# A change to a kernel

A Trainium2 kernel in Tile. Each change is traced through the code before it is run; then its result is given, and at the end why.

## The inputs

From the reference program:

~~~python
D_MODEL = 1024
BATCH = 1
SEQ = 1024
DEPTH = 1
HEAD_DIM = 64
N_HEADS_A = 4
N_HEADS_C = 4
N_HEADS_D = 4
CONV_CH = 4 * HEAD_DIM
CONV_K = 3
MIX_WIDTH = (N_HEADS_A + N_HEADS_C + N_HEADS_D) * HEAD_DIM + CONV_CH
N_GROUPS = MIX_WIDTH // HEAD_DIM
BLOCK = 128
CMP_LEN = 32
CMP_STRIDE = 16
CMP_HIDDEN = 256
SEL_BLOCK = 64
N_SELECT = 16
NSA_WINDOW = 512
N_NSA_BRANCH = 3
DILATED_CONFIGS = ((128, 1), (512, 4), (2048, 16))
D_FF = -(-(8 * D_MODEL) // (3 * 256)) * 256
A_COLS = N_HEADS_A * HEAD_DIM + 6 * HEAD_DIM + N_NSA_BRANCH * N_HEADS_A
IN_COLS = A_COLS + 3 * CONV_CH + 3 * N_HEADS_C * HEAD_DIM + 3 * N_HEADS_D * HEAD_DIM
NEG_INF = -1e30
FORCE_SCORE = 1e6
RMS_EPS = 1e-6
kernel_name = 'hybrid_nsa_conv_stickbreak_dilated'
_drawn_inputs = setup_inputs
def setup_inputs(seed: int = 0) -> dict:
    key = jax.random.key(seed)
    ks = jax.random.split(key, 23)
    L = DEPTH
    hd = HEAD_DIM
    def nrm(k, shape, scale):
        return jax.random.normal(k, shape, jnp.float32) * scale
    def gain(k, shape):
        return 1.0 + 0.02 * jax.random.normal(k, shape, jnp.float32)
    return {
        'x': nrm(ks[0], (BATCH, SEQ, D_MODEL), 1.0),
        'g_mix': gain(ks[1], (L, D_MODEL)),
        'w_in': nrm(ks[2], (L, D_MODEL, IN_COLS), D_MODEL ** -0.5),
        'b_gate': nrm(ks[3], (L, N_NSA_BRANCH * N_HEADS_A), 0.1),
        'g_q_nsa': gain(ks[4], (L, hd)),
        'g_k_cmp': gain(ks[5], (L, hd)),
        'g_k_slc': gain(ks[6], (L, hd)),
        'g_k_win': gain(ks[7], (L, hd)),
        'pe_k_cmp': nrm(ks[8], (L, CMP_LEN, hd), 0.1),
        'pe_v_cmp': nrm(ks[9], (L, CMP_LEN, hd), 0.1),
        'w1_k_cmp': nrm(ks[10], (L, CMP_LEN * hd, CMP_HIDDEN), (CMP_LEN * hd) ** -0.5),
        'w2_k_cmp': nrm(ks[11], (L, CMP_HIDDEN, hd), CMP_HIDDEN ** -0.5),
        'w1_v_cmp': nrm(ks[12], (L, CMP_LEN * hd, CMP_HIDDEN), (CMP_LEN * hd) ** -0.5),
        'w2_v_cmp': nrm(ks[13], (L, CMP_HIDDEN, hd), CMP_HIDDEN ** -0.5),
        'conv_w': nrm(ks[14], (L, CONV_K, CONV_CH), CONV_K ** -0.5),
        'g_q_dil': gain(ks[15], (L, hd)),
        'g_k_dil': gain(ks[16], (L, hd)),
        'g_out': gain(ks[17], (L, MIX_WIDTH)),
        'w_out': nrm(ks[18], (L, MIX_WIDTH, D_MODEL), MIX_WIDTH ** -0.5),
        'g_ffn': gain(ks[19], (L, D_MODEL)),
        'w_gate': nrm(ks[20], (L, D_MODEL, D_FF), D_MODEL ** -0.5),
        'w_up': nrm(ks[21], (L, D_MODEL, D_FF), D_MODEL ** -0.5),
        'w_down': nrm(ks[22], (L, D_FF, D_MODEL), D_FF ** -0.5),
    }
def setup_inputs(seed=0):
    import zlib
    import numpy as np
    out = dict(_drawn_inputs(seed))
    spreads = {}
    factors = {'b_gate': 2.952,
     'g_q_nsa': 8.0,
     'g_k_cmp': 8.0,
     'g_k_slc': 8.0,
     'g_k_win': 8.0,
     'pe_k_cmp': 6.846,
     'g_q_dil': 8.0,
     'g_k_dil': 7.491,
     'g_out': 3.803,
     'g_ffn': 5.057}
    for name, (base, spread) in spreads.items():
        noise = np.random.default_rng([zlib.crc32(name.encode()), seed]).standard_normal(out[name].shape)
        drawn = base * np.exp(spread * noise) if base else spread * noise
        out[name] = jnp.asarray(drawn.astype(out[name].dtype))
    for name, factor in factors.items():
        out[name] = (out[name] * factor).astype(out[name].dtype)
    return out
~~~

## The kernel

This version passes the check below. Parts that the changes do not touch are left out, as marked.

~~~python
import math
from contextlib import ExitStack
import concourse.bass as bass
import concourse.tile as tile
from concourse import mybir
from concourse._compat import with_exitstack
from concourse.masks import make_identity
F32 = mybir.dt.float32
F32R = mybir.dt.float32r
AF = mybir.ActivationFunctionType
OP = mybir.AluOpType
PSUM = bass.MemoryType.PSUM
DRAM = bass.MemoryType.DRAM
T = 1024
D = 1024
NT = T // 128
KT = D // 128
HD = 64
NF = 22
NBLK = 63
EPS = 1e-6
BIG = 1e30
GELU_C = 2.0 * math.sqrt(2.0 / math.pi)
@with_exitstack
def hybrid(ctx, tc, x, gmix, wa1, wa2, wkv, wcv, wd, wc, bgate, gcols, pe, w1, w2,
           convw, gout, wout, gffn, wgate, wup, wdown, c_wa, c_wsp, c_wd, c_wc, c_ind, out):
    nc = tc.nc
    cst = ctx.enter_context(tc.tile_pool(name="cst", bufs=1))
    xp_ = ExitStack()
    xp = xp_.enter_context(tc.tile_pool(name="xp", bufs=1, reuse_waits="tile"))
    wq_ = ExitStack()
    main = wq_.enter_context(tc.tile_pool(name="wp", bufs=1, side="right", reuse_waits="tile"))
    smq = wq_.enter_context(tc.tile_pool(name="smq", bufs=1, side="right", reuse_waits="tile"))
    pp_ = ExitStack()
    ppr = pp_.enter_context(tc.tile_pool(name="ppr", bufs=1, space=PSUM, reuse_waits="tile"))
    dram = ctx.enter_context(tc.tile_pool(name="dram", bufs=1, space=DRAM))
    mixd = dram.tile([8, 128, T], F32, name="mixd")
    nc.scalar.preload_act_table_set("natural_log_exp_and_others")
    ident = cst.tile([128, 128], F32, name="ident")
    make_identity(nc, ident)
    gcol = cst.tile([128, 6], F32, name="gcol")
    gsc = cst.tile([128, 6], F32, name="gsc")
    go = cst.tile([128, KT], F32, name="go")
    cvw = cst.tile([128, 2, 3], F32, name="cvw")
    pet = cst.tile([128, 2, 16], F32, name="pet")
    bgt = cst.tile([128, 12], F32, name="bgt")
    ind = cst.tile([128, 1], F32, name="ind")
    half = cst.tile([128, 16], F32, name="half")
    nc.vector.memset(half, -0.5)
    epst = cst.tile([128, 1], F32, name="epst")
    nc.vector.memset(epst, EPS)
    one1 = cst.tile([128, 1], F32, name="one1")
    nc.vector.memset(one1, 1.0)
    blk1 = cst.tile([128, 128], F32, name="blk1")
# ... lines 55 to 57 left out
    gates = cst.tile([128, NT, 12], F32, name="gates")
    wct = cst.tile([128, 4, 120], F32, name="wct")
    def rsq(dst, ss, n, inv):
        m = sm.tile([128, 16], F32, tag="rsqm", bufs=4, name="rsqm")
        nc.vector.tensor_scalar(m[:, :n], ss, inv, EPS, op0=OP.mult, op1=OP.add)
        nc.gpsimd.tensor_tensor(dst, m[:, :n], half[:, :n], op=OP.pow)
    def f(ap):
        return ap.bitcast(F32)
    def split(dst_hi, dst_lo, raw, eng=None):
        if eng is nc.gpsimd:
            nc.gpsimd.tensor_copy(dst_hi, raw)
        else:
            nc.scalar.activation(dst_hi, raw, AF.Copy)
        nc.gpsimd.tensor_tensor(dst_lo, raw, f(dst_hi), op=OP.subtract)
    WS = 536
    def whl(name):
        return main.tile([128, WS], F32R, tag="whl", bufs=12, name=name)
    def wraw():
        return main.tile([128, WS], F32, tag="raw", bufs=3, name="raw")
    def urgent(fn):
        def g(*a, **k):
            with tc.high_priority():
                return fn(*a, **k)
        return g
    def load_w(src, n, groups, eng=None):
        if isinstance(groups, int):
            groups = [(k, groups) for k in range(0, KT, groups)]
        res = {}
        for k0, kp in groups:
            m = kp * n
            raw = wraw()
            nc.sync.dma_start(raw[:, :m].rearrange("p (k n) -> p k n", n=n), src[:, k0:k0 + kp, :])
            hi, lo = whl("whi"), whl("wlo")
            split(hi[:, :m], lo[:, :m], raw[:, :m], eng)
            for k in range(kp):
                c = slice(k * n, (k + 1) * n)
                res[k0 + k] = (hi[:, c], lo[:, c])
        return res
    att = ExitStack()
    sm = att.enter_context(tc.tile_pool(name="sm", bufs=1, reuse_waits="tile"))
    pat = pp_.enter_context(tc.tile_pool(name="pat", bufs=1, space=PSUM, reuse_waits="tile"))
    def Stile():
        return smq.tile([128, 1024], F32, tag="QK", bufs=10, name="St")
    def S2(name="S"):
        return sm.tile([128, 512], F32, tag="S2", bufs=10, name=name)
    def Ttile():
        return pat.tile([128, 512], F32, tag="T", bufs=2, name="Tp")
    def SPt():
        return pat.tile([128, 512], F32, tag="SP", bufs=3, name="SPp")
    def Ot():
        return pat.tile([128, 512], F32, tag="O", bufs=1, name="Op")
    def PRt():
        return ppr.tile([128, 512], F32, tag="PR", bufs=2, name="PRp")
    XH = xp.tile([128, KT, T], F32R, tag="X", bufs=2, name="XH")
    XL = xp.tile([128, KT, T], F32R, tag="X", bufs=2, name="XL")
    def normed_rows(src, gbc, tmp):
        ss = sm_small.tile([128, 4], F32, tag="ss", bufs=4, name="ss")
        n = D // len(src)
        for i, s in enumerate(src):
            nc.scalar.activation(tmp[:, i * n:(i + 1) * n], s, AF.Square, accum_out=ss[:, i:i + 1])
        if len(src) == 2:
            nc.vector.tensor_tensor(ss[:, 0:1], ss[:, 0:1], ss[:, 1:2], op=OP.add)
        m = sm_small.tile([128, 2], F32, tag="ssm", bufs=4, name="ssm")
        nc.vector.tensor_scalar(m[:, 0:1], ss[:, 0:1], 1.0 / D, EPS, op0=OP.mult, op1=OP.add)
        nc.gpsimd.tensor_tensor(ss[:, 2:3], m[:, 0:1], half[:, 0:1], op=OP.pow)
        for i, s in enumerate(src):
            c = slice(i * n, (i + 1) * n)
            nc.vector.scalar_tensor_tensor(tmp[:, c], s, ss[:, 2:3], gbc[:, c], op0=OP.mult, op1=OP.mult)
    def norm_transpose(src, gbc, t, H, L, tmp, tpool):
        normed_rows([src], gbc, tmp)
        for j in range(2):
            tp = tpool()
            for i in range(4):
                k = 4 * j + i
                nc.tensor.transpose(tp[:, i * 128:(i + 1) * 128], tmp[:, k * 128:(k + 1) * 128], ident)
            tv = tp.rearrange("p (k n) -> p k n", n=128)
            hv = H[:, 4 * j:4 * j + 4, t * 128:(t + 1) * 128]
            nc.scalar.activation(hv, tv, AF.Copy)
            nc.vector.tensor_tensor(L[:, 4 * j:4 * j + 4, t * 128:(t + 1) * 128], tv, f(hv), op=OP.subtract)
    sm_small = cst
    xts = []
    gbc = smq.tile([128, T], F32, tag="QK", bufs=10, name="gbc")
    wA2 = {}
    wraws = []
    for t in range(NT):
        xt = smq.tile([128, T], F32, tag="QK", bufs=10, name="xt")
        nc.sync.dma_start(xt, x[t * 128:(t + 1) * 128, :])
        xts.append(xt)
        if t == 0:
            nc.sync.dma_start(gbc, bass.AP(tensor=gmix.tensor, offset=gmix.offset, ap=[[0, 128], [1, D]]))
        if t < 2:
            wr = sm.tile([128, 2 * T], F32, tag="V", bufs=2, name="wr")
            nc.sync.dma_start(wr[:, :4 * 268].rearrange("p (k n) -> p k n", n=268), wa2[:, 4 * t:4 * t + 4, :])
            wraws.append(wr)
    for dst, src in ((bgt, bgate), (gcol, gcols), (ind, c_ind)):
        nc.sync.dma_start(dst, src)
    nc.vector.tensor_copy(gsc, gcol)
    nc.vector.tensor_scalar(gsc[:, 0:1], gcol[:, 0:1], -1.0 / 8.0, None, op0=OP.mult)
    nc.vector.tensor_scalar(gsc[:, 4:5], gcol[:, 4:5], -1.0 / 8.0, None, op0=OP.mult)
    for k0 in range(0, KT, 2):
        hi, lo = whl("whi"), whl("wlo")
        split(hi, lo, wraws[k0 // 4][:, (k0 % 4) * 268:(k0 % 4 + 2) * 268])
        for k in range(2):
            c = slice(k * 268, (k + 1) * 268)
            wA2[k0 + k] = (hi[:, c], lo[:, c])
    wKV = {}
    for k0 in (0, 4):
        raw = S2("kvr")
        nc.sync.dma_start(raw.rearrange("p (k n) -> p k n", n=128), wkv[:, k0:k0 + 4, :])
        kvt = [sm.tile([128, 512], F32R, tag="S2", bufs=10, name="kv") for _ in range(2)]
        split(kvt[0], kvt[1], raw)
        for k in range(4):
            wKV[k0 + k] = tuple(z[:, k * 128:(k + 1) * 128] for z in kvt)
    for t in range(NT):
        tmp = sm.tile([128, T], F32, tag="W", bufs=2, name="xn")
        norm_transpose(xts[t], gbc, t, XH, XL, tmp, Ttile)
    def mm3(ps, a, b, first, last):
        nc.tensor.matmul(ps, a[0], b[0], start=first, stop=False)
        nc.tensor.matmul(ps, a[0], b[1], start=False, stop=False)
        nc.tensor.matmul(ps, a[1], b[0], start=False, stop=last)
    pend = []
    def tick(n=1):
        for e in list(pend):
            e[0] -= n
            if e[0] <= 0:
                pend.remove(e)
                e[1]()
    def proj_tok(w, n, evac):
        for t in range(NT):
            tick()
            ps = PRt()
            c = slice(t * 128, (t + 1) * 128)
            for k in range(KT):
                mm3(ps[:, :n], (XH[:, k, c], XL[:, k, c]), w[k], k == 0, k == KT - 1)
            with tc.high_priority():
                evac(t, ps)
    def proj_T(w, evac):
        for h in range(2):
            tick()
            ps = PRt()
            c = slice(h * 512, (h + 1) * 512)
            for k in range(KT):
                mm3(ps, w[k], (XH[:, k, c], XL[:, k, c]), k == 0, k == KT - 1)
            with tc.high_priority():
                evac(h, ps)
    def qktile(name):
        return (smq.tile([128, T], F32R, tag="QK", bufs=10, name=name + "h"),
                smq.tile([128, T], F32R, tag="QK", bufs=10, name=name + "l"))
    def vtile(name):
        return sm.tile([128, NT, 2, 128], F32R, tag="V", bufs=2, name=name)
    def v_evac(V, t, src):
        hv = V[:, t, :, 0:64]
        nc.scalar.activation(hv, src, AF.Copy)
        nc.vector.tensor_tensor(V[:, t, :, 64:128], src, f(hv), op=OP.subtract)
    def tk2(name):
        return sm.tile([128, 512], F32, tag="tk", bufs=4, name=name)
    def heads_norm(raw, nh, dst_view, src_view, r_view):
        sq = tk2("sq")
        nc.scalar.activation(sq[:, :nh * 64], raw, AF.Square)
        ss = sm.tile([128, 16], F32, tag="hss", bufs=4, name="hss")
        nc.vector.tensor_reduce(ss[:, :nh], sq[:, :nh * 64].rearrange("p (h d) -> p h d", d=64),
                                axis=mybir.AxisListType.X, op=OP.add)
        rsq(ss[:, 8:8 + nh], ss[:, :nh], nh, 1.0 / HD)
        nc.vector.tensor_tensor(dst_view, src_view, r_view(ss[:, 8:8 + nh]), op=OP.mult)
    @urgent
    def hi_lo(dst, c, src, sc):
        nc.scalar.activation(dst[0][:, c], src, AF.Copy, scale=sc)
        nc.vector.scalar_tensor_tensor(dst[1][:, c], src, sc, f(dst[0][:, c]), op0=OP.mult, op1=OP.subtract)
    class Pairs:
        def __init__(self, dests):
            self.dests = dests
            self.pend = []
        def add(self, t, tile_):
            self.pend.append((t, tile_))
            if len(self.pend) < 2:
                return
            grp, self.pend = self.pend, []
            pend.append([3, lambda: self.flush(grp)])
        def flush(self, grp):
            t0 = grp[0][0]
            for i, (dst, sc) in enumerate(self.dests):
                tp = PRt()
                for j in range(4):
                    s = grp[j // 2][1]
                    o = j % 2 * 256 + i * 128
                    nc.tensor.transpose(tp[:, j * 128:(j + 1) * 128], s[:, o:o + 128], ident)
                hi_lo(dst, slice(t0 * 128, (t0 + 4) * 128), tp, sc)
    def bc(ap, n):
        return ap[:, :, None].to_broadcast([128, ap.shape[1], n])
    def normed(pr):
        hold = {}
        def ev(t, ps):
            if t % 2 == 0:
                hold["raw"] = tk2("raw")
            raw = hold["raw"]
            c = slice(t % 2 * 256, t % 2 * 256 + 256)
            nc.scalar.activation(raw[:, c], ps[:, :256], AF.Copy)
            if t % 2:
                rv = raw.rearrange("p (h d) -> p h d", d=64)
                heads_norm(raw, 8, rv, rv, lambda r: bc(r, 64))
                pr.add(t - 1, raw)
        return ev
    def v_T(V):
        def ev(h, ps):
            raw = tk2("vraw")
            nc.scalar.activation(raw, ps, AF.Copy)
            tp = PRt()
            for j in range(4):
                nc.tensor.transpose(tp[:, j * 128:(j + 1) * 128], raw[:, j * 128:(j + 1) * 128], ident)
            tv = tp.rearrange("p (t h d) -> p t h d", h=2, d=64)
            hv = V[:, 4 * h:4 * h + 4, :, 0:64]
            nc.scalar.activation(hv, tv, AF.Copy)
            nc.vector.tensor_tensor(V[:, 4 * h:4 * h + 4, :, 64:128], tv, f(hv), op=OP.subtract)
        return ev
    load_u = urgent(load_w)
    def proj_dil(hp):
        Q, K, V = qktile("dq"), qktile("dk"), vtile("VD")
        proj_tok(load_u(wd[hp][:, :, 0:256], 256, 2), 256, normed(Pairs([(Q, gsc[:, 4:5]), (K, gsc[:, 5:6])])))
        proj_T(load_u(wd[hp][:, :, 256:384], 128, 4), v_T(V))
        return Q, K, V
    def proj_stick(hp):
        Q, K, V = qktile("cq"), qktile("ck"), vtile("VC")
        for i, (dst, sc) in enumerate(((Q, 0.125), (K, 1.0))):
            proj_T(load_u(wc[hp][:, :, 128 * i:128 * i + 128], 128, 4),
                   lambda h, ps: hi_lo(dst, slice(h * 512, (h + 1) * 512), ps, sc))
        proj_T(load_u(wc[hp][:, :, 256:384], 128, 4), v_T(V))
        return Q, K, V
    ks, kw = qktile("ks"), qktile("kw")
    q01, q23 = qktile("q01"), qktile("q23")
    VA = vtile("VA")
    prk = Pairs([(ks, gsc[:, 2:3]), (kw, gsc[:, 3:4])])
    kraw = {}
    def ev_a2(t, ps):
        if t % 2 == 0:
            kraw["r"] = tk2("rawk")
        raw = kraw["r"]
        nc.scalar.activation(raw[:, t % 2 * 128:t % 2 * 128 + 128], ps[:, :128], AF.Copy)
        v_evac(VA, t, ps[:, 128:256].rearrange("p (h d) -> p h d", d=64))
        g = sm.tile([128, 12], F32, tag="gt", bufs=2, name="gt")
# ... lines 297 to 311 left out
    for dst, src in ((pet, pe), (wct, c_wc), (go, gout), (cvw, convw)):
        nc.sync.dma_start(dst, src)
    KK, VV = Stile(), Stile()
    def ev_kv(h, ps):
        o = h * 512
        for r0, dst in ((0, KK), (64, VV)):
            src = ps[r0:r0 + 64, :]
            nc.scalar.activation(dst[0:64, o:o + 512], src, AF.Copy)
            if h == 0:
                nc.vector.tensor_copy(dst[64:128, 0:496], src[:, 16:512])
            else:
                nc.vector.tensor_copy(dst[64:128, 496:1008], src)
    proj_T(wKV, ev_kv)
    kcT = cst.tile([128, 64], F32, name="kcT")
    vcHL = cst.tile([64, 128], F32R, name="vcHL")
    for z, src in ((0, KK), (1, VV)):
        BL = Stile()
        bv = BL[:, :16 * 63].rearrange("p (l n) -> p l n", n=63)
        sv = bass.AP(tensor=src.tensor, offset=src.offset, ap=[src.ap[0], [1, 16], [16, 63]])
        nc.vector.tensor_tensor(bv, sv, pet[:, z, :, None].to_broadcast([128, 16, 63]), op=OP.add)
        ps = [SPt(), SPt()]
# ... lines 333 to 350 left out
        w2t = sm.tile([128, 512], F32, tag="S2", bufs=10, name="w2t")
# ... lines 352 to 356 left out
        if z == 0:
            kc = sm.tile([128, 512], F32, tag="S2", bufs=10, name="kc")
            ss = sm.tile([128, 16], F32, tag="hss", bufs=4, name="hss")
# ... lines 360 to 371 left out
    proj_tok(load_w(wa1, 256, 2), 256, normed(Pairs([(q01, gsc[:, 0:1]), (q23, gsc[:, 0:1])])))
    def qk_pair(Q, K, qt, c0, n):
        ps = [SPt(), SPt()]
        qc = slice(qt * 128, (qt + 1) * 128)
        kc_ = slice(c0, c0 + n)
        for i, (a, b) in enumerate(((0, 0), (0, 1), (1, 0))):
            for h in range(2):
                r = slice(h * 64, (h + 1) * 64)
                nc.tensor.matmul(ps[h][:, :n], Q[a][r, qc], K[b][r, kc_], start=i == 0, stop=i == 2)
        return ps
    def chunks(j0, L):
        res = []
        c = j0
        while c < L:
            w = min(512, L - c)
            res.append((c, w, max(256, w)))
            c += w
        return res
    def reduce_min(S, ps, W, mm, first):
        nc.vector.tensor_tensor_reduce(S, ps, W, op0=OP.add, op1=OP.min, scale=1.0,
                                       scalar=3e38 if first else mm, accum_out=mm)
    def evac_T(tp, ranges, zero=None):
        ph = sm.tile([128, 512], F32R, tag="pth", bufs=2, name="pth")
        pl = sm.tile([128, 512], F32R, tag="ptl", bufs=2, name="ptl")
        for rows, c0, c1 in ranges:
            nc.scalar.activation(ph[:rows, c0:c1], tp[:rows, c0:c1], AF.Copy)
            nc.vector.tensor_tensor(pl[:rows, c0:c1], tp[:rows, c0:c1], f(ph[:rows, c0:c1]), op=OP.subtract)
        if zero is not None:
            nc.gpsimd.memset(f(ph[:, zero:zero + 128]), 0.0)
            nc.gpsimd.memset(f(pl[:, zero:zero + 128]), 0.0)
        return ph, pl
    def pv(o, items, first=True, last=True):
        n = len(items)
        for g in range(0, n, 2):
# ... lines 406 to 425 left out
    def o_evac(o, writes):
        tmp = sm.tile([128, 256], F32, tag="otmp", bufs=2, name="otmp")
        nc.scalar.activation(tmp[64:128, :], o[64:128, :256], AF.Copy)
        for dst, c0, c1 in writes:
            nc.vector.tensor_tensor(dst, o[0:64, c0:c1], tmp[64:128, c0:c1], op=OP.add)
    def mixtile():
        return sm.tile([128, 256], F32, tag="MO", bufs=2, name="MO")
    def qtmp(name):
        return smq.tile([128, T], F32, tag="QK", bufs=10, name=name)
    stores = []
    def finish(k8, c0, n, m, tmp):
        nc.scalar.activation(tmp, m, AF.Square)
        for h in range(0, n, 512):
# ... lines 439 to 443 left out
        nc.scalar.activation(tmp, tmp, AF.Exp, scale=-0.5)
        nc.vector.tensor_tensor(m, m, tmp, op=OP.mult)
# ... lines 446 to 448 left out
    def flush_stores():
        while stores:
            nc.sync.dma_start(*stores.pop(0))
    def tk():
        return sm.tile([128, 256], F32, tag="otmp", bufs=2, name="tk")
    def attn_nsa(hp, Q):
        Wt = [sm.tile([128, T], F32, tag="W", bufs=2, name="W") for _ in range(2)]
        Wsp = [sm.tile([128, 128], F32, tag="Wsp", bufs=2, name="Wsp") for _ in range(2)]
# ... lines 457 to 459 left out
        for qt in range(NT):
            if qt % 2 == 0:
                MO = mixtile()
            L = 128 * (qt + 1)
# ... lines 464 to 481 left out
            def small():
                return (sm.tile([128, 2], F32, tag="mm", bufs=6, name="mm"),
                        sm.tile([128, 4], F32, tag="ll", bufs=6, name="ll"))
            def branch(b, K, chs, special, first):
                mm, ll = small()
                S = [[], []]
# ... lines 488 to 507 left out
            Sc = sm.tile([128, 2, 64], F32, tag="Sc", bufs=2, name="Sc")
# ... lines 509 to 512 left out
            for h in range(2):
                reduce_min(Sc[:, h, :63], ps[h][:, :63], wct[:, 2 * hp + h, 8 * (7 - qt):8 * (7 - qt) + 63],
                           mm[:, h:h + 1], True)
            norm(0, [[Sc[:, 0, :63]], [Sc[:, 1, :63]]], mm, ll)
            tp = Ttile()
            for h in range(2):
                nc.tensor.transpose(tp[:63, h * 128:(h + 1) * 128], Sc[:, h, :63], ident)
            ph, pl = evac_T(tp, [(63, 0, 256)])
            nc.tensor.matmul(o[:, :256], vcHL[:63, :], ph[:63, :256], start=True, stop=False)
            nc.tensor.matmul(o[:, :256], vcHL[:63, :], pl[:63, :256], start=False, stop=False)
            pv(o, branch(1, ks, chunks(0, L), False, False), first=False, last=False)
            wch = chunks(0, L) if qt < 4 else [(j0, 384, 384), (j0 + 384, 256, 256)]
            pv(o, branch(2, kw, wch, qt >= 4, False), first=False)
            mv = MO[:, qt % 2 * 128:qt % 2 * 128 + 128]
            o_evac(o, [(mv[h * 64:(h + 1) * 64, :], h * 128, (h + 1) * 128) for h in range(2)])
            if qt % 2:
                finish(hp, qt * 128 - 128, 256, MO, tk())
    def pv_heads(P, V, qp, k8):
        MO = mixtile()
        for h in range(2):
            o = Ot()
            items = []
            for k in range(2 * qp + 2):
                ci, c = k // 4, slice((k % 4) * 128, (k % 4 + 1) * 128)
                items.append((P[h, 0, ci][:, c] if k <= 2 * qp else None, P[h, 1, ci][:, c], V[:, k, h, :]))
            pv(o, items)
            o_evac(o, [(MO[h * 64:(h + 1) * 64, :], 0, 256)])
        finish(k8, qp * 256, 256, MO, tk())
    def attn_dil(hp, Q, K, V):
        Wt = [sm.tile([128, T], F32, tag="W", bufs=2, name="W") for _ in range(2)]
        for h in range(2):
            nc.sync.dma_start(Wt[h], c_wd[2 * hp + h])
        for qp in range(NT // 2):
            P = {}
            mm = sm.tile([128, 4], F32, tag="mm", bufs=6, name="mm")
            ll = sm.tile([128, 8], F32, tag="ll", bufs=6, name="ll")
            two = qp >= 2
            for j in range(2):
                qt = 2 * qp + j
                L = 128 * (qt + 1)
                w0 = 128 * (7 - qt)
                chs = chunks(0, L)
                for ci, (c0, w, n) in enumerate(chs):
                    ps = qk_pair(Q, K, qt, c0, n)
                    for h in range(2):
                        P[h, j, ci] = S2()
                        reduce_min(P[h, j, ci][:, :w], ps[h][:, :w], Wt[h][:, w0 + c0:w0 + c0 + w],
                                   mm[:, 2 * h + j:2 * h + j + 1], ci == 0)
                for h in range(2):
                    i = 2 * h + j
                    for ci, (c0, w, n) in enumerate(chs):
                        S = P[h, j, ci][:, :w]
# ... lines 565 to 569 left out
            for h in range(2):
                for j in range(2):
                    for ci, (c0, w, n) in enumerate(chunks(0, 128 * (2 * qp + j + 1))):
                        S = P[h, j, ci][:, :w]
                        nc.vector.tensor_scalar(S, S, ll[:, 2 * h + j:2 * h + j + 1], None, op0=OP.mult)
            pv_heads(P, V, qp, 6 + hp)
    def attn_stick(hp, Q, K, V):
        for qp in range(NT // 2):
            P = {}
            car = {}
            for ci in range(qp // 2, -1, -1):
                for j in range(2):
                    qt = 2 * qp + j
                    c0 = ci * 512
                    w = min(512, 128 * (qt + 1) - c0)
                    diag = ci == qp // 2
                    ps = qk_pair(Q, K, qt, c0, max(256, w))
                    for h in range(2):
                        z = ps[h][:, :w]
                        S = P[h, j, ci] = S2()
                        S = S[:, :w]
# ... lines 591 to 594 left out
                        if diag:
                            nc.gpsimd.affine_select(S[:, w - 128:w], S[:, w - 128:w], pattern=[[-1, 128]],
                                                    compare_op=OP.is_gt, fill=0.0, base=0, channel_multiplier=1)
                        R = S2("R")
                        nc.vector.tensor_tensor_scan(R[:, :w][:, ::-1], one1.to_broadcast([128, w]), S[:, ::-1],
                                                     initial=0.0 if diag else car[h, j],
                                                     op0=OP.mult, op1=OP.add)
                        if ci:
                            car[h, j] = sm.tile([128, 1], F32, tag="car", bufs=8, name="car")
                            nc.gpsimd.tensor_copy(car[h, j], R[:, 0:1])
                        nc.vector.tensor_tensor(S, z, R[:, :w], op=OP.subtract)
                        if diag:
                            nc.gpsimd.affine_select(S[:, w - 128:w], S[:, w - 128:w], pattern=[[-1, 128]],
                                                    compare_op=OP.is_gt, fill=-BIG, base=0, channel_multiplier=1)
                        nc.scalar.activation(S, S, AF.Exp)
            pv_heads(P, V, qp, 4 + hp)
    def conv(i):
        y, cu = qtmp("cy"), qtmp("cu")
        hs = [slice(h * 512, (h + 1) * 512) for h in range(2)]
        w = load_u(wcv[3 * i], 128, 4)
        proj_T(w, lambda h, ps: nc.scalar.activation(y[:, hs[h]], ps, AF.Copy))
        w = load_u(wcv[3 * i + 1], 128, 4)
        proj_T(w, lambda h, ps: nc.vector.tensor_tensor(cu[:, hs[h]], ps, y[:, hs[h]], op=OP.mult))
        nc.scalar.activation(y, cu, AF.Copy, scale=cvw[:, i, 2:3])
        for s in (1, 2):
            nc.vector.scalar_tensor_tensor(y[:, s:], cu[:, :T - s], cvw[:, i, 2 - s:3 - s], y[:, s:],
                                           op0=OP.mult, op1=OP.add)
        w = load_u(wcv[3 * i + 2], 128, 4)
        proj_T(w, lambda h, ps: nc.vector.tensor_tensor(y[:, hs[h]], ps, y[:, hs[h]], op=OP.mult))
        finish(2 + i, 0, T, y, cu)
    def gained(k, dst, tile_, c=slice(0, T)):
        nc.sync.dma_start(tile_, mixd[k][:, c])
        nc.scalar.activation(dst[0], tile_, AF.Copy, scale=go[:, k:k + 1])
        nc.vector.scalar_tensor_tensor(dst[1], tile_, go[:, k:k + 1], f(dst[0]), op0=OP.mult, op1=OP.subtract)
    tick(9)
    attn_nsa(0, q01)
    attn_nsa(1, q23)
    for i in range(2):
        conv(i)
    qkv = proj_dil(0)
    tick(9)
    attn_dil(0, *qkv)
    qkv = proj_dil(1)
    tick(9)
    attn_dil(1, *qkv)
    qkv = proj_stick(0)
    tick(9)
    attn_stick(0, *qkv)
    qkv = proj_stick(1)
    tick(9)
    attn_stick(1, *qkv)
    flush_stores()
    MH = xp.tile([128, KT, T], F32R, tag="X", bufs=2, name="MH")
    ML = xp.tile([128, KT, T], F32R, tag="X", bufs=2, name="ML")
    for k in (0, 1, 2, 3, 6, 7, 4):
        gained(k, (MH[:, k, :], ML[:, k, :]), qtmp("gm"))
    X2 = []
    for h in range(2):
        for p in range(NT // 2):
            v = qtmp("x2").rearrange("p (a n) -> p a n", a=2)
            src = x[p * 256:(p + 1) * 256, h * 512:(h + 1) * 512]
            nc.sync.dma_start(v, src.rearrange("(a p) n -> p a n", p=128))
            X2.append(v)
    def x2(t, h):
        return X2[h * (NT // 2) + t // 2][:, t % 2, :]
    CH = ((0, 256), (256, 256), (512, 256), (768, 256))
    def out_stage(c0, n, ks_, groups, mh, ml, eng):
        w = load_u(wout[:, :, c0:c0 + n], n, groups, eng)
        for t in range(NT):
            ps = PRt()
            c = slice(t * 128, (t + 1) * 128)
            for k in ks_:
                mm3(ps[:, :n], (mh(k)[:, c], ml(k)[:, c]), w[k], k == ks_[0], k == ks_[-1])
            xv = x2(t, c0 // 512)[:, c0 % 512:c0 % 512 + n]
            nc.vector.tensor_tensor(xv, ps[:, :n], xv, op=OP.add)
    for c0, n in CH:
        out_stage(c0, n, (0, 1, 2, 3, 6, 7, 4), ((0, 2), (2, 2), (6, 2), (4, 1)),
                  lambda k: MH[:, k, :], lambda k: ML[:, k, :], nc.gpsimd)
    M5 = qktile("M5")
    for h in range(2):
        c = slice(h * 512, (h + 1) * 512)
        gained(5, (M5[0][:, c], M5[1][:, c]), wraw()[:, :512], c)
    w5 = []
    for h in range(2):
        raw = wraw()
        nc.sync.dma_start(raw[:, :512], wout[:, 5, h * 512:(h + 1) * 512])
        hi, lo = whl("whi"), whl("wlo")
        split(hi[:, :512], lo[:, :512], raw[:, :512])
        w5.append((hi[:, :512], lo[:, :512]))
    att.close()
    xp_.close()
    x2d = [[dram.tile([128, 512], F32, name=f"x2d{t}{h}") for h in range(2)] for t in range(NT)]
    hd = [[dram.tile([128, 512], F32, name=f"hd{k}{h}") for h in range(2)] for k in range(NF)]
    bp_ = ExitStack()
    bp = bp_.enter_context(tc.tile_pool(name="bp", bufs=1, reuse_waits="tile"))
    lp_ = ExitStack()
    lp = lp_.enter_context(tc.tile_pool(name="lp", bufs=1, reuse_waits="tile"))
    BN = ("B11", "B21", "B22", "T1", "T2", "T3", "T4")
    BO = {n: tuple(bp.tile([128, 4, 512], F32R, name=n + p) for p in "hl") for n in BN}
    gfb = lp.tile([128, T], F32, name="gfb")
    nc.sync.dma_start(gfb, bass.AP(tensor=gffn.tensor, offset=gffn.offset, ap=[[0, 128], [1, D]]))
    def ln2(t):
        c = slice(t * 128, (t + 1) * 128)
        for h in range(2):
            ps = PRt()
            o = slice(h * 512, (h + 1) * 512)
            mm3(ps, (M5[0][:, c], M5[1][:, c]), w5[h], True, True)
            nc.vector.tensor_tensor(x2(t, h), ps, x2(t, h), op=OP.add)
            nc.sync.dma_start(x2d[t][h], x2(t, h))
        tmp = lp.tile([128, T], F32, tag="nt", bufs=2, name="nt")
        normed_rows([x2(t, 0), x2(t, 1)], gfb, tmp)
        res = []
        for j in range(2):
            tp = SPt() if j else Ttile()
            for i in range(4):
                k = 4 * j + i
                nc.tensor.transpose(tp[:, i * 128:(i + 1) * 128], tmp[:, k * 128:(k + 1) * 128], ident)
            res.append(tp)
        return res
    for t in range(4):
        c = slice(t * 128, (t + 1) * 128)
        def put(name, src, eng):
            hi, lo = (z[:, :, c] for z in BO[name])
            sv = src.rearrange("p (k n) -> p k n", n=128)
            nc.scalar.activation(hi, sv, AF.Copy)
            eng.tensor_tensor(lo, sv, f(hi), op=OP.subtract)
        def diff(a, b):
            d = lp.tile([128, 512], F32, tag="df", bufs=3, name="df")
            nc.vector.tensor_tensor(d, a, b, op=OP.subtract)
            return d
        b11, b21 = ln2(t)
        put("B11", b11, nc.vector)
        put("B21", b21, nc.vector)
        b12, b22 = ln2(t + 4)
        c12 = lp.tile([128, 512], F32, tag="df", bufs=3, name="c12")
        nc.scalar.activation(c12, b12, AF.Copy)
        t1 = diff(c12, b11)
        put("T1", t1, nc.gpsimd)
        t3 = diff(b22, c12)
        put("T3", t3, nc.gpsimd)
        t2 = diff(b22, t1)
        put("B22", b22, nc.vector)
        put("T2", t2, nc.gpsimd)
        t4 = diff(b21, t2)
        put("T4", t4, nc.gpsimd)
    lp_.close()
    wq_.close()
    pp_.close()
    fwp = ctx.enter_context(tc.tile_pool(name="fwp", bufs=1, side="right", reuse_waits="tile"))
    f1_ = ExitStack()
    f1 = f1_.enter_context(tc.tile_pool(name="f1", bufs=1, side="right", reuse_waits="tile"))
    pf = ctx.enter_context(tc.tile_pool(name="pf", bufs=1, space=PSUM, reuse_waits="tile"))
    def PF():
        return pf.tile([128, 512], F32, tag="pf", bufs=8, name="pf")
    def fraw():
        return fwp.tile([128, T], F32, tag="fraw", bufs=4, name="fraw")
    def fw(i):
        return fwp.tile([128, 2, 512], F32R, tag="ab"[i], bufs=5 - i, name="fw")
    nfw = [0]
    def tmp1(name):
        return f1.tile([128, 512], F32, tag="f1t", bufs=12, name=name)
    def add(eng, d, a, b, op=OP.add):
        eng.tensor_tensor(d, a, b, op=op)
        return d
    def winograd(src, i):
        raw = []
        for j in range(2):
            r = fraw()
            nc.sync.dma_start(r, src[2 * i + j])
            raw.append(r)
        a11, a12, a21, a22 = raw[0][:, :512], raw[0][:, 512:], raw[1][:, :512], raw[1][:, 512:]
        def part(a, eng):
            nfw[0] += 1
            wt = fw(nfw[0] % 2)
            nc.scalar.activation(wt[:, 0, :], a, AF.Copy)
            eng.tensor_tensor(wt[:, 1, :], a, f(wt[:, 0, :]), op=OP.subtract)
            return wt
        def ssum(a, b, op):
            return add(nc.vector, f1.tile([128, 512], F32, tag="fs", bufs=5, name="fs"), a, b, op)
        def prod(wt, bname):
            ps = PF()
            bh, bl = BO[bname]
            for k in range(4):
                c = slice(k * 128, (k + 1) * 128)
                nc.tensor.matmul(ps, wt[:, 0, c], bh[:, k, :], start=k == 0, stop=False)
                nc.tensor.matmul(ps, wt[:, 0, c], bl[:, k, :], start=False, stop=False)
                nc.tensor.matmul(ps, wt[:, 1, c], bh[:, k, :], start=False, stop=k == 3)
            return ps
        p = prod(part(a11, nc.gpsimd), "B11")
        p1 = tmp1("p1")
        nc.scalar.activation(p1, p, AF.Copy)
        s1 = ssum(a21, a22, OP.add)
        s2 = ssum(s1, a11, OP.subtract)
        u2 = add(nc.vector, tmp1("u2"), prod(part(s2, nc.vector), "T2"), p1)
        p = prod(part(s1, nc.vector), "T1")
        p5 = tmp1("p5")
        nc.scalar.activation(p5, p, AF.Copy)
        add(nc.vector, p1, prod(part(a12, nc.gpsimd), "B21"), p1)
        s3 = ssum(a11, a21, OP.subtract)
        u3 = add(nc.vector, tmp1("u3"), prod(part(s3, nc.vector), "T3"), u2)
        s4 = ssum(a12, s2, OP.subtract)
        add(nc.vector, u2, prod(part(s4, nc.vector), "B22"), u2)
        add(nc.gpsimd, u2, u2, p5)
        add(nc.gpsimd, p5, u3, p5)
        add(nc.vector, u3, prod(part(a22, nc.gpsimd), "T4"), u3)
        return p1, u2, u3, p5
    for i in range(NF // 2):
        g = winograd(wgate, i)
        sg = []
        for c in g:
            nc.scalar.activation(c, c, AF.Silu)
            sg.append(c)
        u = winograd(wup, i)
        for j in range(4):
            add(nc.vector, sg[j], u[j], sg[j], OP.mult)
            (nc.gpsimd if i == NF // 2 - 1 else nc.sync).dma_start(hd[2 * i + j // 2][j % 2], sg[j])
    f1_.close()
    bp_.close()
    f2 = ctx.enter_context(tc.tile_pool(name="f2", bufs=1, reuse_waits="tile"))
    def part2(raw, k, i, eng):
        if k < 4:
            wt = fw(i)
        else:
            wt = f2.tile([128, 2, 512], F32R, tag="hw"[i], bufs=NF - 4, name="hw")
        nc.scalar.activation(wt[:, 0, :], raw, AF.Copy)
        eng.tensor_tensor(wt[:, 1, :], raw, f(wt[:, 0, :]), op=OP.subtract)
        return wt
    def fetch(n, k):
        th, dh = PASSES[n]
        raw = fraw()
        if n % 2 == 0:
            nc.sync.dma_start(raw[:, :512], hd[k][th])
        if n != 2:
            nc.sync.dma_start(raw[:, 512:], wdown[k, :, dh * 512:(dh + 1) * 512])
        if n % 2 == 0:
            hs[k] = part2(raw[:, :512], k, 0, nc.vector)
        if n != 2:
            ws[k] = part2(raw[:, 512:], k, 1, nc.vector if n + k // 4 == 0 else nc.gpsimd)
    hs, ws = {}, {}
    PASSES = ((0, 0), (0, 1), (1, 1), (1, 0))
    with tc.high_priority():
        for k in range(4):
            fetch(0, k)
    for n, (th, dh) in enumerate(PASSES):
        o = slice(dh * 512, (dh + 1) * 512)
        ps = [PF() for _ in range(4)]
        def step(k, t):
            c = slice(t * 128, (t + 1) * 128)
            mm3(ps[t], (hs[k][:, 0, c], hs[k][:, 1, c]), (ws[k][:, 0, :], ws[k][:, 1, :]), k == 0, k == NF - 1)
        for k in range(NF):
            if n + k // 4:
# ... lines 846 to 849 left out
        for t in range(4):
            for k in range(NF - 4, NF):
                step(k, t)
            r = f2.tile([128, 512], F32, tag="x2", bufs=3, name="x2r")
            nc.sync.dma_start(r, x2d[4 * th + t][dh])
            nc.vector.tensor_tensor(r, ps[t], r, op=OP.add)
            nc.sync.dma_start(out[(4 * th + t) * 128:(4 * th + t + 1) * 128, o], r)
def _layout(i):
    import numpy as np
    f32 = np.float32
    w = np.asarray(i["w_in"])[0]
    widths = [256, 64, 64, 64, 64, 64, 64, 12, 256, 256, 256, 256, 256, 256, 256, 256, 256]
    names = "qa kca vca ksa vsa kwa vwa g cb cc cu qc kc vc qd kd vd".split()
    off = dict(zip(names, np.cumsum([0] + widths[:-1])))
    wid = dict(zip(names, widths))
    def cols(*parts):
        idx = np.concatenate([np.arange(off[p[0]] + (p[1] if len(p) > 1 else 0),
                                        off[p[0]] + (p[2] if len(p) > 1 else wid[p[0]])) for p in parts])
        return np.ascontiguousarray(w[:, idx].reshape(8, 128, len(idx)).transpose(1, 0, 2))
    d = {}
# ... lines 870 to 878 left out
    two = lambda n: np.tile(np.asarray(i[n])[0], 2)
    d["gcols"] = np.stack([two(n) for n in ("g_q_nsa", "g_k_cmp", "g_k_slc", "g_k_win", "g_q_dil", "g_k_dil")], 1)
    def pe2(n):
        p = np.asarray(i[n])[0]
        return np.concatenate([p[:16].T, p[16:].T], 0)
    d["pe"] = np.stack([pe2("pe_k_cmp"), pe2("pe_v_cmp")], 1)
    def w1l(n):
        a = np.asarray(i[n])[0].reshape(32, 64, 256)
        return np.concatenate([a[:16].transpose(1, 0, 2), a[16:].transpose(1, 0, 2)], 0)
# ... lines 888 to 903 left out
    mult = (dist <= 128) * 1 + ((dist % 4 == 0) & (dist <= 512)) * 1 + (dist % 16 == 0) * 1
# ... lines 905 to 911 left out
_INS = ["x", "gmix", "wa1", "wa2", "wkv", "wcv", "wd", "wc", "bgate", "gcols", "pe", "w1", "w2", "convw", "gout",
        "wout", "gffn", "wgate", "wup", "wdown", "c_wa", "c_wsp", "c_wd", "c_wc", "c_ind"]
def kernel(**inputs):
# ... lines 915 to 923 left out
    for n in _INS:
        a = d[n]
        arrays[f"in_{n}_dram"] = a
        args.append(nc.dram_tensor(f"in_{n}_dram", a.shape, _mybir.dt.from_np(a.dtype), kind="ExternalInput").ap())
    args.append(nc.dram_tensor("out_0_dram", (T, D), _mybir.dt.float32, kind="ExternalOutput").ap())
# ... lines 929 to 933 left out
~~~

## The check

Each version is built for the chip and then run in the instruction-level simulator with its race detector on. The run must end, and the outputs must be finite and agree with the reference within bounds. A version can fail by a data race, a semaphore race, a deadlock, NaN or inf, wrong values, a read of memory that it has not written, or a refusal by the build. The simulator fills memory that was never written with NaN and refuses most reads of bytes that still belong to an earlier tile. Tile gives a tile its slot at its first write; tiles of one tag take their slots in the order in which the code first writes them, while other ready work may be reordered; a deadlock over slots is found when the kernel is built. The race detector takes semaphore waits and drains, with what follows from them, as order. Queue order serves between TensorE's matmuls and transposes, except in the row-tile case below; on another engine it does not order a compute instruction's write after an earlier compute instruction's read, whatever the distance. It also counts as data races, when nothing orders them, two engines on one PSUM bank and 32-partition quadrant, reads included; two matmuls from different row tiles of one tiling mode into one bank and quadrant; and two Pool instructions in which different Q7 cores both read or both write the same 16 partitions, the cores being counted from each operand's start partition. A wait on an engine's compute instruction covers its earlier compute instructions. Most reads of SBUF or PSUM bytes last written under another tensor's name are refused, padding included.

## Change 1, to the kernel above

~~~diff
--- before.py
+++ after.py
@@ -110,7 +110,7 @@
         return ppr.tile([128, 512], F32, tag="PR", bufs=2, name="PRp")
     XH = xp.tile([128, KT, T], F32R, tag="X", bufs=2, name="XH")
     XL = xp.tile([128, KT, T], F32R, tag="X", bufs=2, name="XL")
-    def normed_rows(src, gbc, tmp):
+    def normed_rows(src, gbc, tmp, dst=None):
         ss = sm_small.tile([128, 4], F32, tag="ss", bufs=4, name="ss")
         n = D // len(src)
         for i, s in enumerate(src):
@@ -122,7 +122,8 @@
         nc.gpsimd.tensor_tensor(ss[:, 2:3], m[:, 0:1], half[:, 0:1], op=OP.pow)
         for i, s in enumerate(src):
             c = slice(i * n, (i + 1) * n)
-            nc.vector.scalar_tensor_tensor(tmp[:, c], s, ss[:, 2:3], gbc[:, c], op0=OP.mult, op1=OP.mult)
+            d = dst[i] if dst else tmp[:, c]
+            nc.vector.scalar_tensor_tensor(d, s, ss[:, 2:3], gbc[:, c], op0=OP.mult, op1=OP.mult)
     def norm_transpose(src, gbc, t, H, L, tmp, tpool):
         normed_rows([src], gbc, tmp)
         for j in range(2):
@@ -648,39 +649,51 @@
     ML = xp.tile([128, KT, T], F32R, tag="X", bufs=2, name="ML")
     for k in (0, 1, 2, 3, 6, 7, 4):
         gained(k, (MH[:, k, :], ML[:, k, :]), qtmp("gm"))
-    X2 = []
-    for h in range(2):
-        for p in range(NT // 2):
-            v = qtmp("x2").rearrange("p (a n) -> p a n", a=2)
-            src = x[p * 256:(p + 1) * 256, h * 512:(h + 1) * 512]
-            nc.sync.dma_start(v, src.rearrange("(a p) n -> p a n", p=128))
-            X2.append(v)
+    X2 = {}
+    def load_x2(h, p):
+        v = qtmp("x2").rearrange("p (a n) -> p a n", a=2)
+        src = x[p * 256:(p + 1) * 256, h * 512:(h + 1) * 512]
+        nc.sync.dma_start(v, src.rearrange("(a p) n -> p a n", p=128))
+        X2[h, p] = v
     def x2(t, h):
-        return X2[h * (NT // 2) + t // 2][:, t % 2, :]
-    CH = ((0, 256), (256, 256), (512, 256), (768, 256))
-    def out_stage(c0, n, ks_, groups, mh, ml, eng):
-        w = load_u(wout[:, :, c0:c0 + n], n, groups, eng)
-        for t in range(NT):
+        return X2[h, t // 2][:, t % 2, :]
+    def out_mm(w, c0, n, ks_, ts):
+        for t in ts:
             ps = PRt()
             c = slice(t * 128, (t + 1) * 128)
             for k in ks_:
-                mm3(ps[:, :n], (mh(k)[:, c], ml(k)[:, c]), w[k], k == ks_[0], k == ks_[-1])
+                mm3(ps[:, :n], (MH[:, k, c], ML[:, k, c]), w[k], k == ks_[0], k == ks_[-1])
             xv = x2(t, c0 // 512)[:, c0 % 512:c0 % 512 + n]
             nc.vector.tensor_tensor(xv, ps[:, :n], xv, op=OP.add)
-    for c0, n in CH:
-        out_stage(c0, n, (0, 1, 2, 3, 6, 7, 4), ((0, 2), (2, 2), (6, 2), (4, 1)),
-                  lambda k: MH[:, k, :], lambda k: ML[:, k, :], nc.gpsimd)
-    M5 = qktile("M5")
+    for q in range(4):
+        load_x2(0, q)
+    early = (0, 1, 2, 3, 6, 7, 4)
+    for c0 in (0, 256):
+        w = load_w(wout[:, :, c0:c0 + 256], 256, ((0, 2), (2, 2), (6, 2), (4, 1)), nc.gpsimd)
+        out_mm(w, c0, 256, early, range(NT))
+    late = (0, 1, 2, 3, 4, 6, 7, 5)
+    w2_ = load_w(wout[:, :, 512:768], 256, 2, nc.gpsimd)
+    w3_ = load_w(wout[:, :, 768:1024], 256, ((0, 2), (2, 2)), nc.gpsimd)
+    wv = sm.tile([128, 4, 512], F32R, tag="V", bufs=2, name="wv")
+    for i, k0 in enumerate((4, 6)):
+        raw = wraw()
+        nc.sync.dma_start(raw[:, :512].rearrange("p (k n) -> p k n", n=256), wout[:, k0:k0 + 2, 768:1024])
+        split(wv[:, 2 * i, :], wv[:, 2 * i + 1, :], raw[:, :512], nc.gpsimd)
+        for k in range(2):
+            w3_[k0 + k] = tuple(wv[:, 2 * i + j, k * 256:(k + 1) * 256] for j in range(2))
+    raw = wraw()
+    nc.sync.dma_start(raw[:, :512], wout[:, 5, 0:512])
+    w5 = [sm.tile([128, 512], F32R, tag="tk", bufs=4, name="w5") for _ in range(2)]
+    split(w5[0], w5[1], raw[:, :512], nc.gpsimd)
     for h in range(2):
         c = slice(h * 512, (h + 1) * 512)
-        gained(5, (M5[0][:, c], M5[1][:, c]), wraw()[:, :512], c)
-    w5 = []
-    for h in range(2):
-        raw = wraw()
-        nc.sync.dma_start(raw[:, :512], wout[:, 5, h * 512:(h + 1) * 512])
-        hi, lo = whl("whi"), whl("wlo")
-        split(hi[:, :512], lo[:, :512], raw[:, :512])
-        w5.append((hi[:, :512], lo[:, :512]))
+        gained(5, (MH[:, 5, c], ML[:, 5, c]), wraw()[:, :512], c)
+        ts = range(4 * h, 4 * h + 4)
+        out_mm({5: w5}, 0, 512, (5,), ts)
+        for q in range(2):
+            load_x2(1, 2 * h + q)
+        out_mm(w2_, 512, 256, late, ts)
+        out_mm(w3_, 768, 256, late, ts)
     att.close()
     xp_.close()
     x2d = [[dram.tile([128, 512], F32, name=f"x2d{t}{h}") for h in range(2)] for t in range(NT)]
@@ -689,54 +702,54 @@
     bp = bp_.enter_context(tc.tile_pool(name="bp", bufs=1, reuse_waits="tile"))
     lp_ = ExitStack()
     lp = lp_.enter_context(tc.tile_pool(name="lp", bufs=1, reuse_waits="tile"))
-    BN = ("B11", "B21", "B22", "T1", "T2", "T3", "T4")
+    BN = ("B22", "T1", "T2", "T3", "T4", "B11", "B21")
     BO = {n: tuple(bp.tile([128, 4, 512], F32R, name=n + p) for p in "hl") for n in BN}
     gfb = lp.tile([128, T], F32, name="gfb")
     nc.sync.dma_start(gfb, bass.AP(tensor=gffn.tensor, offset=gffn.offset, ap=[[0, 128], [1, D]]))
     def ln2(t):
-        c = slice(t * 128, (t + 1) * 128)
+        xs = [x2(t, 0), x2(t, 1)]
         for h in range(2):
-            ps = PRt()
-            o = slice(h * 512, (h + 1) * 512)
-            mm3(ps, (M5[0][:, c], M5[1][:, c]), w5[h], True, True)
-            nc.vector.tensor_tensor(x2(t, h), ps, x2(t, h), op=OP.add)
-            nc.sync.dma_start(x2d[t][h], x2(t, h))
-        tmp = lp.tile([128, T], F32, tag="nt", bufs=2, name="nt")
-        normed_rows([x2(t, 0), x2(t, 1)], gfb, tmp)
+            nc.sync.dma_start(x2d[t][h], xs[h])
+        normed_rows(xs, gfb, lp.tile([128, T], F32, tag="nt", bufs=2, name="nt"), xs)
+    def rows(t):
         res = []
         for j in range(2):
             tp = SPt() if j else Ttile()
             for i in range(4):
-                k = 4 * j + i
-                nc.tensor.transpose(tp[:, i * 128:(i + 1) * 128], tmp[:, k * 128:(k + 1) * 128], ident)
+                nc.tensor.transpose(tp[:, i * 128:(i + 1) * 128], x2(t, j)[:, i * 128:(i + 1) * 128], ident)
             res.append(tp)
         return res
+    def put(name, src, eng, t):
+        c = slice(t % 4 * 128, t % 4 * 128 + 128)
+        hi, lo = (z[:, :, c] for z in BO[name])
+        sv = src.rearrange("p (k n) -> p k n", n=128)
+        nc.scalar.activation(hi, sv, AF.Copy)
+        eng.tensor_tensor(lo, sv, f(hi), op=OP.subtract)
+    def diff(a, b):
+        d = lp.tile([128, 512], F32, tag="df", bufs=3, name="df")
+        nc.vector.tensor_tensor(d, a, b, op=OP.subtract)
+        return d
+    with tc.high_priority():
+        for t in range(4):
+            ln2(t)
+            b11, b21 = rows(t)
+            put("B11", b11, nc.vector, t)
+            put("B21", b21, nc.vector, t)
     for t in range(4):
-        c = slice(t * 128, (t + 1) * 128)
-        def put(name, src, eng):
-            hi, lo = (z[:, :, c] for z in BO[name])
-            sv = src.rearrange("p (k n) -> p k n", n=128)
-            nc.scalar.activation(hi, sv, AF.Copy)
-            eng.tensor_tensor(lo, sv, f(hi), op=OP.subtract)
-        def diff(a, b):
-            d = lp.tile([128, 512], F32, tag="df", bufs=3, name="df")
-            nc.vector.tensor_tensor(d, a, b, op=OP.subtract)
-            return d
-        b11, b21 = ln2(t)
-        put("B11", b11, nc.vector)
-        put("B21", b21, nc.vector)
-        b12, b22 = ln2(t + 4)
+        ln2(t + 4)
+        b12, b22 = rows(t + 4)
         c12 = lp.tile([128, 512], F32, tag="df", bufs=3, name="c12")
         nc.scalar.activation(c12, b12, AF.Copy)
+        b11, b21 = rows(t)
         t1 = diff(c12, b11)
-        put("T1", t1, nc.gpsimd)
+        put("T1", t1, nc.gpsimd, t)
         t3 = diff(b22, c12)
-        put("T3", t3, nc.gpsimd)
+        put("T3", t3, nc.gpsimd, t)
         t2 = diff(b22, t1)
-        put("B22", b22, nc.vector)
-        put("T2", t2, nc.gpsimd)
+        put("B22", b22, nc.vector, t)
+        put("T2", t2, nc.gpsimd, t)
         t4 = diff(b21, t2)
-        put("T4", t4, nc.gpsimd)
+        put("T4", t4, nc.gpsimd, t)
     lp_.close()
     wq_.close()
     pp_.close()
~~~

### Trace

1. The diff, hunk by hunk:
 - `normed_rows` gains `dst`; with it the scaled row goes to `dst[i]` instead of `tmp[:, c]`.
 - `X2` becomes a dict filled by `load_x2(h, p)` (tag QK, 10 bufs). `out_stage` becomes `out_mm` (PR banks, `MH`/`ML`).
 - Columns 0:512 run seven k early and k=5 later. Columns 512:1024 run all eight k. New `w2_`, `w3_` (whl, 12), `wv` (V, 2), `w5` (tk, 4). `M5` is gone, and `gained(5)` writes `MH[:,5]`/`ML[:,5]`.
 - The `BN` order changes. `ln2` loses its matmuls and its transposes move to `rows`, which writes T and SP banks. `put` and `diff` are hoisted, `put` takes `t`, and the B11/B21 work sits under `tc.high_priority()`.

2. `normed_rows` on its old path: `norm_transpose` passes no `dst`, so `d = tmp[:, c]` as before. On the new path `xs = [x2(t,0), x2(t,1)]`, n = 512, slices 0:512 and 512:1024 of `gfb`. The squares still go to the `nt` tile and sum into `ss[:,0:1]`, `ss[:,1:2]`. Both Square reads precede the in-place write in program order, and the scale factor depends on both sums. The write has the same address and step as its input `s`, so no element is overwritten before its own read. All three inputs are SBUF from partition 0, fp32, legal for VectorE.

3. Does the in-place write destroy the residual? `nc.sync.dma_start(x2d[t][h], xs[h])` is traced before `normed_rows`. The later VectorE write to the same bytes is a write after read that Tile tracks, so a wait on the DMA goes in. `x2d` holds the unnormalised row, which the last pass reads. Nothing later needs the unnormalised `x2(t, h)`.

4. Coverage of the output projection. For c0 = 0 and 256, `early` adds k 0,1,2,3,6,7,4 into `x2(t,0)`. The call `out_mm({5: w5}, 0, 512, (5,), ts)` has `w[5]` = [hi, lo], start and last both true, `ps[:, :512]` exactly one bank, and adds to `x2(t,0)[:, 0:512]`. Eight k in all. For c0 = 512 and 768 `late` holds 0,1,2,3,4,6,7,5: eight, start on 0 and stop on 5. No k is missing or doubled.

5. Weight indices. `w2_` with groups = 2 gives keys 0..7, m = 512 ≤ 536. `w3_` gives keys 0..3. The loop adds i=0, k0=4 → 4,5 from `wv[:,0]` and `wv[:,1]`; i=1, k0=6 → 6,7 from `wv[:,2]` and `wv[:,3]`. Slices 0:256 and 256:512 match the `(k n)` layout of the DMA. For k=5 both halves were written by `split` under the name `wv`. Every read is within written bytes.

6. Columns of `MH[:,5]`. h=0: c = 0:512, ts = 0..3, token columns 0..511. h=1: c = 512:1024, ts = 4..7, columns 512..1023. Each read follows its write in the code. `load_x2(1, 2h+q)` gives p = 0,1 for h=0 (t 0..3) and p = 2,3 for h=1 (t 4..7), each before `out_mm(w2_, 512, ...)`. No missing key and no unwritten read.

7. Slots, could they cycle?
 - whl: the two early passes take 8 tiles each. `w2_` takes 8 and `w3_` 4, together exactly 12. These last until h=1. No later whl tile is written, since the old `w5` loads are gone. The first ones wait only for the early passes' matmuls, which depend on none of them.
 - raw: 3 bufs, each released after its split or `gained`, in code order.
 - QK: 7 `gm` tiles free after `gained`; 8 `x2` stay live out of 10. With `M5` gone, the demand is lower than before.
 - V: `wv` takes a slot of an ended `VC`; 4·512 = 2048 elements equals NT·2·128. tk: two of four, with `vraw` tiles ended.
 No wait leads back to its own producer.

8. Lifetimes over `att.close()` and `xp_.close()`. `wv` and `w5` live in `sm`, `MH`/`ML` in `xp`; the last reads are in `out_mm(w3_, ...)` at h=1, traced before both closes. `ln2` no longer reads weights. `x2` lives in `smq`, closed with `wq_` after the loops. `pat` hangs on `pp_`, so T and SP are still open.

9. Does the new `BN` order with high priority write B11 over live data? The seven pairs are 14·8 KiB = 112 KiB as before, only permuted. X tiles fill 2·32 KiB after `cst` on that side, and `bp` starts there too, so B11 at 80 KiB and B21 at 96 KiB of it lie over former `sm` bytes, possibly those of `wv`. Their first writes wait for the old tiles' releases, and priority orders only ready work. The awaited matmuls use PR banks and weight slots, none of which the high-priority block holds. Held T/SP banks therefore block nobody upstream.

10. PSUM in the second loop, t=0: `rows(4)` takes T and SP, `rows(0)` takes T and SP: T 2 of 2, SP 2 of 3. `b12` ends at `c12`, `b11` at `t1`. `b22` ends after t3, t2 and `put("B22")`, `b21` at `t4`. At t=1, `rows(5)` takes the freed T and the third SP; `rows(1)`'s SP waits for `b22`, whose readers are all earlier. In the first loop each T/SP tile ends at its `put`. df, 3 bufs: c12, t1, t3; t2 takes c12's slot after t3 was formed, t4 takes t1's after t2 and `put("T1")`. At t=3 the same counts hold.

11. Are `rows(t)` values right the second time? `x2(t, j)` stays normalised after its single `ln2(t)`: 0..3 in the first loop, 4..7 in the second. j=0 columns i·128 correspond to old k=i, j=1 to old k=4+i. `put` uses `t % 4 * 128`, giving 0, 128, 256, 384. Same b11, b21, b12, b22 as before. Input and `ident` are both fp32.

12. Legality and neighbours. `split(..., nc.gpsimd)` uses only SBUF operands. GpSimd `put` calls receive `df` tiles in SBUF (T1..T4), while PSUM sources B11, B21, B22 go to VectorE, with one PSUM input each. `diff(b22, c12)`, `diff(c12, b11)`, `diff(b22, t1)`, `diff(b21, t2)` each have one PSUM input, which keeps the Trainium skill's PSUM rule that a VectorE instruction takes at most one tensor from there. The copy into `c12` preserves that.

13. Omitted lines: `finish` queues the mixd stores unseen, but `flush_stores()` still precedes every `gained`, and `mixd` is a tracked DRAM tile. Nothing changed there.

14. Weighing: no printed line gives a fault. The riskiest new access is the in-place write of `x2` beside the `x2d` store, closed by the store being traced first on the same tile. Next is the early B11 write over `sm` bytes, closed by the tile-level release waits. The remaining doubt is a scheduling cycle among exactly filled slots, for which no edge was found. The forecast is a pass.

Verdict before the run: it passes the check (chance of passing: 84 in 100).

### Result

The version passed the check.

## Why change 1 passed

A near version deadlocked:

~~~text
DeadlockException: Deadlock detected!
Tile whi_8309 (needed by I-8311, InstTensorCopy from kernel.py::68) is waiting for a slot of tag 'whl' of pool 'wp' (bufs=12); all of that tag's slots are held by whi_8264, whi_8270, whi_8276, whi_8282, whi_8288, whi_8294, wlo_8265, wlo_8271, wlo_8277, wlo_8283, wlo_8289, wlo_8295.
If the tiles on a line above must be live at the same time, raise bufs= for their tag or give some of them another tag.
  line 942, in kernel: with _tile.TileContext(nc) as tc:
~~~

From that version to this one:

~~~diff
--- before.py
+++ after.py
@@ -684,5 +684,5 @@
     raw = wraw()
     nc.sync.dma_start(raw[:, :512], wout[:, 5, 0:512])
-    w5 = (whl("whi")[:, :512], whl("wlo")[:, :512])
+    w5 = [sm.tile([128, 512], F32R, tag="tk", bufs=4, name="w5") for _ in range(2)]
     split(w5[0], w5[1], raw[:, :512], nc.gpsimd)
     for h in range(2):
~~~

The tightest place is tag `whl` with `bufs=12`. `load_w(..., 256, 2, nc.gpsimd)` for `w2_` takes four pairs, 8 tiles. `w3_` with `((0, 2), (2, 2))` takes 4 more, so all 12 slots are held. Both sets are read again by `out_mm(w2_, 512, 256, late, ts)` and `out_mm(w3_, 768, 256, late, ts)` at h=1, so no slot frees earlier.

The near version took `w5` from `whl("whi")` and `whl("wlo")`, a 13th and 14th tile. Its message names `whi_8309` waiting, with six `whi` and six `wlo` holding every slot; the waiting `InstTensorCopy` is likely the `nc.gpsimd.tensor_copy(dst_hi, raw)` of `split(w5[0], w5[1], ...)`. `out_mm({5: w5}, ...)` needs that copy, and its PR tiles are first written before those of `w2_` and `w3_`. The releases therefore lie behind the waiting copy: a cycle.

The rule comes from the message and the stated slot order: when all of its tag's slots are held, a tile waits until a holder of its tag is released. Here `w5` is drawn from `tag="tk", bufs=4`, whose earlier tiles have finished, and `wv` puts the last four k of `w3_` on tag `V`. Nothing beyond twelve then asks for `whl`.

The trace in hindsight. The forecast was right. Step 7 decided it: it counted "`w2_` takes 8 and `w3_` 4, together exactly 12", noted that they last until h=1 and that no later `whl` tile is written, and placed `w5` in two of four `tk` slots. Step 7 did not spell out the cycle that one more `whl` pair would close; the near version's message supplies it. Step 9 placed B11 over possible `wv` bytes by a guess at pool placement, and step 13 rested on the left-out lines of `finish`. The pass settles the doubt about exactly filled slots, and in the simulator the early B11 write and the in-place write of `x2`. Chip behaviour: not run.

To carry over. When weights are preloaded and kept across a split token loop, count the live tiles per tag against `bufs`, and if a further tile needed before their last read would exceed it, raise `bufs=` for that tag or give the tile another tag whose slots are not all held by live tiles.
